# A change to a kernel

A Trainium2 kernel in raw Bass. Each change is traced through the code before it is run; then its result is given, and at the end why.

## The inputs

From the reference program:

~~~python
D_MODEL = 1024
BATCH = 1
SEQ = 512
DEPTH = 1
MEM_TOKENS = 256
D_FF = 2816
NORM_EPS = 1e-6
GDN_HEADS = 4
GDN_HEAD_DIM = 128
GDN_WIDTH = GDN_HEADS * GDN_HEAD_DIM
GDN_CONV = 4
GDN_CHUNK = 64
MOBA_HEADS = 4
MOBA_HEAD_DIM = 64
MOBA_WIDTH = MOBA_HEADS * MOBA_HEAD_DIM
MOBA_BLOCK = 256
MOBA_TOPK = 3
MOBA_Q_BLOCK = 128
MEM_HEADS = 4
MEM_HEAD_DIM = 64
MEM_WIDTH = MEM_HEADS * MEM_HEAD_DIM
D_MIX = GDN_WIDTH + MOBA_WIDTH + MEM_WIDTH
IN_SPLITS = (GDN_WIDTH, GDN_WIDTH, GDN_WIDTH, GDN_WIDTH, GDN_HEADS, GDN_HEADS,
             MOBA_WIDTH, MOBA_WIDTH, MOBA_WIDTH, MEM_WIDTH)
kernel_name = "hymba_gdn_moba_macaron_layer"
_drawn_inputs = setup_inputs
def setup_inputs(seed: int = 0) -> dict:
    key = jax.random.key(seed)
    ks = jax.random.split(key, 24)
    f32 = jnp.float32
    L = DEPTH
    d_in = sum(IN_SPLITS)
    def dense(k, fan_in, fan_out):
        return jax.random.normal(k, (L, fan_in, fan_out), f32) * fan_in ** -0.5
    def gain(k, n):
        return 1.0 + 0.02 * jax.random.normal(k, (L, n), f32)
    dt = jnp.exp(jax.random.uniform(ks[8], (L, GDN_HEADS), f32, math.log(1e-3), math.log(1e-1)))
    return {
        "x": jax.random.normal(ks[0], (BATCH, SEQ, D_MODEL), f32),
        "mem": jax.random.normal(ks[1], (BATCH, MEM_TOKENS, D_MODEL), f32),
        "ffn1_norm": gain(ks[2], D_MODEL),
        "ffn1_w_gate": dense(ks[3], D_MODEL, D_FF),
        "ffn1_w_up": dense(ks[4], D_MODEL, D_FF),
        "ffn1_w_down": dense(ks[5], D_FF, D_MODEL),
        "mix_norm": gain(ks[6], D_MODEL),
        "w_in": dense(ks[7], D_MODEL, d_in),
        "gdn_conv_w": jax.random.normal(ks[9], (L, GDN_CONV, 3 * GDN_WIDTH), f32) * GDN_CONV ** -0.5,
        "gdn_a_log": jnp.log(jax.random.uniform(ks[10], (L, GDN_HEADS), f32, 1.0, 16.0)),
        "gdn_dt_bias": dt + jnp.log(-jnp.expm1(-dt)),
        "gdn_out_norm": gain(ks[11], GDN_HEAD_DIM),
        "moba_q_norm": gain(ks[12], MOBA_HEAD_DIM),
        "moba_k_norm": gain(ks[13], MOBA_HEAD_DIM),
        "mem_norm": gain(ks[14], D_MODEL),
        "w_mem_kv": dense(ks[15], D_MODEL, 2 * MEM_WIDTH),
        "mem_q_norm": gain(ks[16], MEM_HEAD_DIM),
        "mem_k_norm": gain(ks[17], MEM_HEAD_DIM),
        "w_out": dense(ks[18], D_MIX, D_MODEL),
        "ffn2_norm": gain(ks[19], D_MODEL),
        "ffn2_w_gate": dense(ks[20], D_MODEL, D_FF),
        "ffn2_w_up": dense(ks[21], D_MODEL, D_FF),
        "ffn2_w_down": dense(ks[22], D_FF, D_MODEL),
    }
def setup_inputs(seed=0):
    import zlib
    import numpy as np
    out = dict(_drawn_inputs(seed))
    spreads = {}
    factors = {'ffn1_norm': 5.773,
     'mix_norm': 4.022,
     'gdn_out_norm': 20.352,
     'moba_q_norm': 196.241,
     'moba_k_norm': 144.86,
     'mem_norm': 32.981,
     'mem_q_norm': 27.458,
     'mem_k_norm': 33.616,
     'ffn2_norm': 34.517}
    for name, (base, spread) in spreads.items():
        noise = np.random.default_rng([zlib.crc32(name.encode()), seed]).standard_normal(out[name].shape)
        drawn = base * np.exp(spread * noise) if base else spread * noise
        out[name] = __import__('jax').numpy.asarray(drawn.astype(out[name].dtype))
    for name, factor in factors.items():
        out[name] = (out[name] * factor).astype(out[name].dtype)
    return out
~~~

## The kernel

This version passes the check below. Parts that the changes do not touch are left out, as marked.

~~~python
from contextlib import ExitStack
import concourse.bass as bass
from concourse import mybir
F32 = mybir.dt.float32
F32R = mybir.dt.float32r
ALU = mybir.AluOpType
ACT = mybir.ActivationFunctionType
AX = mybir.AxisListType
P = 128
T = 512
NC_ = T // P
D = 1024
KD = D // P
M = 256
MC = M // P
FG = 2816 // 256
H = 4
DH = 64
EPS = 1e-6
SCALE = DH ** -0.5
LEVELS = 7
SLOPES = [2.0 ** (-8.0 * (h + 1) / H) for h in range(H)]
# ... lines 23 to 34 stand in the diff
HALF = T // 2
# ... lines 36 to 46 stand in the diff
C_SEL = C_REL + T
C_N = C_SEL + 2
# ... lines 49 to 55 left out
def build(nc, stream, fast_stream, x_in, mem_in, ab_in, small_in, const_in, out):
    with ExitStack() as ctx:
# ... lines 58 to 79 left out
        raw, _, _ = place("raw", [P, RAW, 2048])
# ... lines 81 to 125 left out
        two = 2 * one
# ... lines 127 to 139 left out
        gbuf, _, nxt = place("gbuf", [P, 2, T], at=mid)
        hhi, _, nxt = place("hhi", [P, 4, T], F32R, at=nxt)
        hlo, _, nxt2 = place("hlo", [P, 4, T], F32R, at=nxt)
# ... lines 143 to 161 left out
        EIGHT = 2 * K2 * HALF * 4
# ... lines 163 to 167 left out
        raw_down = [place(f"raw_down{f}", [P, 2048], at=(kt_at + EIGHT, dec_at)[f])[0] for f in range(2)]
# ... lines 169 to 195 left out
        def places(pos, n):
            while n:
                at = (PIECE // 128 + pos) % SLOTS
                m = min(n, SLOTS - at)
                yield at * PIECE, m * PIECE
                pos, n = pos + m, n - m
# ... lines 202 to 208 stand in the diff
            return {T_B11: x_block(f, 0, 0), T_1: tt[f][T_1][2][:], T_3: x_block(f, 0, 1), T_2: tt[f][T_2][2][:],
                    T_B21: x_block(f, 1, 0), T_4: tt[f][T_4][2][:], T_B22: x_block(f, 1, 1)}[j]
        def quarters(tiles, b, i):
            q = tiles[:, 2 * b:2 * b + 2, :].rearrange("p a (l t) -> p (a l) t", l=2)
            return q[:, 0::3, :] if i == 0 else q[:, 1:3, :]
        def two(i):
            return gbuf[:, i, :].rearrange("p (l t) -> p l t", l=2)
# ... lines 216 to 232 left out
        gain_ready, cv_raw = sem("gain_ready"), sem("cv_raw")
        x_sem = [sem(f"x_in{i}") for i in range(NP)]
        raw_in = [sem(f"raw_in{i}") for i in range(RAW)]
        w_hi, w_lo, w_used = sem("w_hi"), sem("w_lo"), sem("w_used")
        fast_in = [sem(f"fast_in{g}") for g in range(3)]
        xn_ready, t_sum, t_hi, t_lo, t2_lo = (sem(n) for n in ("xn_ready", "t_sum", "t_hi", "t_lo", "t2_lo"))
        s_ready, f_hi, f_lo, f_down_lo, f_used = (
            sem(n) for n in ("s_ready", "f_hi", "f_lo", "f_down_lo", "f_used"))
# ... lines 241 to 248 left out
        ck_raw, ck_sq, rmk_ready, ckbc_ps, ck_ready = (
            sem(n) for n in ("ck_raw", "ck_sq", "rmk_ready", "ckbc_ps", "ck_ready"))
# ... lines 251 to 253 left out
        gate_done, gate_scaled, silu_done, up_done = (
            sem(n) for n in ("gate_done", "gate_scaled", "silu_done", "up_done"))
        silu_scaled, h_done, h_hi, h_lo = sem("silu_scaled"), sem("h_done"), sem("h_hi"), sem("h_lo")
# ... lines 257 to 310 left out
        def _(sp):
            def part(u, c0, c1, done):
                sp.dma_start(raw[:, u % RAW, c0:c1], stream[u:u + 1, :, c0:c1].rearrange("o p n -> (o p) n")
                             ).then_inc(done, 16)
            sp.dma_start(small[:], small_in).then_inc(small_sem, 16)
            for i in range(NP):
                k0, k1 = PIECES[i], PIECES[i + 1]
                part(0, 256 * k0, 256 * k1, w0_in[i] if i < NP - 1 else raw_in[0])
                sp.dma_start(x[:, k0:k1, :], x_in[:, k0:k1, :]).then_inc(x_sem[i], 16)
            part(1, 0, 1024, half_in[0])
            part(1, 1024, 2048, raw_in[1])
            for i in range(2):
                sp.dma_start(memx[:, 4 * i:4 * i + 4, :], mem_in[:, 4 * i:4 * i + 4, :]).then_inc(mem_sems[i], 16)
            sp.wait_ge(w_lo, 1)
            part(2, 0, 1024, half_in[1])
            part(2, 1024, 2048, raw_in[0])
            sp.dma_start(cst[:, 0:C_LEV], const_in[:, 0:C_LEV]).then_inc(cst_in, 16)
            sp.dma_start(cst[:, C_SEL:C_N], const_in[:, C_SEL:C_N]).then_inc(cst_in, 16)
            sp.wait_ge(w_lo, 2)
            part(3, 0, 1024, half_in[2])
            part(3, 1024, 2048, raw_in[1])
            sp.dma_start(abr[:], ab_in).then_inc(ab_sem, 16)
            sp.dma_start(cst[:, C_LEV:C_SEL], const_in[:, C_LEV:C_SEL]).then_inc(masks_in, 16)
            def unit(u):
                sp.dma_start(raw[:, u % RAW, :], stream[u:u + 1, :, :].rearrange("o p n -> (o p) n")
                             ).then_inc(raw_in[u % RAW], 16)
            def fast(f, i, g):
                n = (3 * FAST + 1) * f + 3 * i + g
                sp.dma_start(raw_of(f, g), fast_stream[n:n + 1, :, :].rearrange("o p n -> (o p) n")
                             ).then_inc(fast_in[g], 16)
            def ffn_units(f):
# ... lines 342 to 355 stand in the diff
                sp.dma_start(raw_of(f, 2), fast_stream[n:n + 1, :, :].rearrange("o p n -> (o p) n")
                             ).then_inc(fast_in[2], 16)
            for u in range(EARLY, U_IN):
                sp.wait_ge(w_lo, u + 1 - RAW)
                unit(u)
# ... lines 361 to 367 stand in the diff
            ffn_units(1)
            for d in range(KD):
                sp.wait_ge(x_added, 2 * KD * FG - KD + d + 1)
                sp.dma_start(out[:, d, :], x[:, d, :]).then_inc(out_done, 16)
            sp.wait_ge(out_done, 16 * KD)
        @block.gpsimd
        def _(pool):
            def split(u):
                pool.wait_ge(w_hi, u + 1)
                nc.gpsimd.tensor_tensor(wlo[:, u % RING, :], raw[:, u % RAW, :],
                                        whi[:, u % RING, :].bitcast(F32), ALU.subtract).then_inc(w_lo, 1)
            nc.gpsimd.memset(warm[:].bitcast(F32), 0.0).then_inc(warm_ready, 1)
            pool.wait_ge(w_lo, EARLY)
            def piece_low(f, i, q):
# ... lines 382 to 385 left out
                pos = BODY * i + q
                pool.wait_ge(f_hi, (BODY * FAST + 4) * f + pos + 1)
                for ring_at, n in places(pos, 1):
                    nc.gpsimd.tensor_tensor(in_ring(wlo, ring_at, n), whole[:, PIECE * at:PIECE * (at + 1)],
                                            in_ring(whi, ring_at, n).bitcast(F32), ALU.subtract).then_inc(f_lo, 1)
            def ffn_low(f):
                for i in range(FAST):
                    for q in range(POOLED):
                        piece_low(f, i, q)
                        if i == 0 and q == 3:
                            pool.wait_ge(t_hi, 7 * f + T_2 + 1)
                            pool.wait_ge(t_sum, 4 * f + 4)
# ... lines 398 to 402 left out
            def masks(pair, l):
                if l == 0:
                    pool.wait_ge(at_ready, 4 * pair + 4)
                    if pair == 1:
                        pool.wait_ge(w_used, U_OUT)
# ... lines 408 to 432 left out
            for u in range(U_OUT + 2, UNITS):
                split(u)
            ffn_low(1)
        @block.scalar
        def _(act):
# ... lines 438 to 445 stand in the diff
            def sqrt(n, width, c0=0):
                act.wait_ge(mean_ready, n + 1)
                A.activation(root[:, c0:c0 + width], msq_[:, c0:c0 + width], ACT.Sqrt).then_inc(root_ready, 1)
            def x_parts(stage, gain, ready, unit=None):
                for d in range(KD):
                    if d == 3 and unit is not None:
                        weight_hi(unit)
# ... lines 453 to 455 left out
            def part_hi(u, c0, c1, landed, count, done):
                act.wait_ge(landed, count)
                A.activation(whi[:, u % RING, c0:c1], raw[:, u % RAW, c0:c1], ACT.Copy).then_inc(done, 1)
            def x_high(stage, gain, d):
                A.activation(x_hi[stage][:, d, :], x[:, d, :], ACT.Copy, scale=col(gain + d)).then_inc(a_hi, 1)
# ... lines 461 to 475 left out
            A.activation(gain_qk[:, 0:1], col(S_MQ), ACT.Copy, scale=col(S_MK)).then_inc(gain_ready, 1)
            A.activation(gain_qk[:, 1:2], col(S_CQ), ACT.Copy, scale=col(S_CK)).then_inc(gain_ready, 1)
            for d in range(KD):
                x_square(0, d)
            for i in range(2):
                act.wait_ge(mem_sems[i], 16)
                for k in range(4 * i, 4 * i + 4):
                    A.activation(memhi[:, k, :], memx[:, k, :], ACT.Copy, scale=col(S_GMEM + k)).then_inc(mem_hi, 1)
            part_hi(2, 0, 1024, half_in[1], 16, piece_hi)
            part_hi(2, 1024, 2048, raw_in[0], 32, w_hi)
            act.wait_ge(w_used, 1)
# ... lines 487 to 490 left out
            A.activation(abhi[:], abr[:], ACT.Copy).then_inc(ab_hi, 1)
            sqrt(0, NC_)
            weight_hi(4)
            act.wait_ge(ck_ps, 2)
            for c in range(MC):
                A.activation(ck_rows[:, c, :], psum[4 + c][:, 0:M], ACT.Copy).then_inc(ck_raw, 1)
# ... lines 497 to 508 stand in the diff
                elif j in (T_1, T_3, T_2):
                    act.wait_ge(t_sum, 4 * f + j)
                elif j == T_4:
# ... lines 512 to 522 stand in the diff
                    g = 2 if q >= 14 else 0 if q in (0, 1, 2, 3, 8, 9, 10) else 1
                    src, at = {0: ("raw", 3), 1: ("sum", 0), 4: ("raw", 3), 5: ("sum", 0), 8: ("raw", 0), 10: ("sum", 3),
                               11: ("raw", 0), 13: ("sum", 3), 14: ("raw", 0)}[q]
                    if src == "raw":
                        act.wait_ge(fast_in[g], 16 * ((FAST + (g == 2)) * f + i + 1))
                    else:
# ... lines 529 to 537 stand in the diff
                    act.wait_ge(f_used, USED * f + last - SLOTS + 2)
                whole = raw_of(f, g) if src == "raw" else sums[f][g][:]
                c0 = PIECE * at
                for ring_at, m in places(pos, n):
                    A.activation(in_ring(whi, ring_at, m), whole[:, c0:c0 + m], ACT.Copy).then_inc(f_hi, m // PIECE)
                    c0 += m
            def p6_copy(f, i, g):
                n = 2 * (FAST * f + i) + g
                act.wait_ge(four_done, n + 1)
                A.activation(p6[:, g, :], psum[2 * g][:, HALF:T], ACT.Copy).then_inc(p6_sb, 1)
# ... lines 548 to 561 stand in the diff
                        pieces_high(f, 0, 8, 2)
                    pieces_high(f, i, 10, 1)
                    pieces_high(f, i, 11, 2)
                    pieces_high(f, i, 13, 1)
                    p6_copy(f, i, 0)
                    pieces_high(f, i, 14, 4)
                    if i < FAST - 1:
                        pieces_high(f, i + 1, 0, 1)
                    p6_copy(f, i, 1)
                    fast_silu(f, i, 0)
                    if i < FAST - 1:
                        pieces_high(f, i + 1, 1, 3)
# ... lines 574 to 602 stand in the diff
            def qk_square(q):
                act.wait_ge(qkv_ready, q + 1)
                if q == 4:
                    act.wait_ge(qk_turned, 1)
                A.activation(sqk[:, q % 4, :], qkv[:, q, :], ACT.Square).then_inc(sqk_ready, 1)
            def qk_row_copy(g):
                act.wait_ge(qk_rows, g + 1)
                A.activation(sqk[:, 0, :], psum[6][:], ACT.Copy).then_inc(qk_row_sb, 1)
            x_parts(1, S_GM, lambda d: act.wait_ge(x_added, KD * (FG - 1) + d + 1))
            for n in range(6):
                weight_hi(U_IN + n + 2)
                if n == 0:
                    sqrt(1, NC_)
                    sqrt(2, MC)
                    sqrt(3, 4 * MC)
                for q in (2 * n, 2 * n + 1):
# ... lines 619 to 622 left out
                    elif q == 5:
# ... lines 624 to 635 left out
            def att_row_copy():
                act.wait_ge(att_summed, 1)
                A.activation(sqa[:, 2, :], psum[7][:], ACT.Copy).then_inc(att_row_sb, 1)
# ... lines 639 to 648 left out
            def prep_values(c):
                act.wait_ge(prep_ps[4], c + 1)
                for h in range(H):
                    A.activation(qkv[:, 8 + h, c * P:(c + 1) * P], heads(PREP_BANKS[c][2])[:, h, :],
                                 ACT.Copy, scale=gcol(G_IRK, h, c)).then_inc(bv_ready, 1)
            def level_copy(pair, l):
                act.wait_ge(y_ps, n_y(pair, l) + 1)
                if l < LAST:
                    for e in range(2):
                        A.activation(ty[pair][:, :, M + P * e:M + P * (e + 1)],
                                     psum[Y_BANKS[e]][:, 0:M].rearrange("p (j t) -> p j t", j=2),
                                     ACT.Copy).then_inc(y_sb, 1)
                    A.activation(ty[pair][:, :, 0:M], psum[T_BANK][:, :].rearrange("p (j t) -> p j t", j=2),
                                 ACT.Copy).then_inc(y_sb, 1)
                else:
                    y = ty[pair][half[1], :, :].rearrange("p j t -> p (j t)")[:, 0:T]
                    A.activation(y, psum[Y_BANKS[0]][half[1], :], ACT.Copy).then_inc(y_sb, 1)
                    for r in reversed(half):
                        A.activation(xt[r, 2 * pair:2 * pair + 2, :, r], pairs_of(T_BANK)[r, :, :, :],
                                     ACT.Copy).then_inc(y_sb, 1)
# ... lines 669 to 677 left out
            def mem_copy(p):
                act.wait_ge(pt_ps, p + 1)
                A.activation(mem_ptr[:], psum[TURN_BANKS[0]][:, :].rearrange("p (e b t) -> p e b t", e=2, b=MC),
                             ACT.Copy).then_inc(pt_sb, 1)
# ... lines 682 to 851 left out
            for h in range(H):
# ... lines 853 to 855 left out
                A.activation(ahi[:, h, :], qkv[:, 8 + h, :], ACT.Copy).then_inc(y_hi, 1)
            weight_hi(U_OUT + 3)
            weight_hi(U_OUT + 4)
            x_parts(2, S_G2, lambda d: act.wait_ge(xo_added, d + 1), U_OUT + 5)
# ... lines 860 to 882 stand in the diff
            V = nc.vector
# ... lines 884 to 891 left out
            def rsqrt(n, width, dst, done, c0=0):
# ... lines 893 to 898 left out
                V.scalar_tensor_tensor(out=dst, in0=t, scalar=1.5, in1=i0, op0=ALU.add,
                                       op1=ALU.mult).then_inc(done, 1)
# ... lines 901 to 905 left out
            def sum_tiles(sq, done):
                link(V.tensor_tensor(sq[:, 0:4, :], sq[:, 0:4, :], sq[:, 4:8, :], ALU.add))
                link(V.tensor_tensor(sq[:, 0:2, :], sq[:, 0:2, :], sq[:, 2:4, :], ALU.add))
                V.tensor_tensor(sq[:, 0, :], sq[:, 0, :], sq[:, 1, :], ALU.add).then_inc(done, 1)
# ... lines 910 to 949 left out
            def part_lo(u, c0, c1, split, count, done):
                dve.wait_ge(split, count)
                V.tensor_tensor(wlo[:, u % RING, c0:c1], raw[:, u % RAW, c0:c1],
                                whi[:, u % RING, c0:c1].bitcast(F32), ALU.subtract).then_inc(done, 1)
# ... lines 954 to 994 left out
            def ck_scale():
                dve.wait_ge(ck_raw, MC)
                rows = ck_rows[:].rearrange("p c (h d) -> p (c h) d", h=H)
                V.tensor_tensor(rows, rows, rmk[:].rearrange("p c h -> p (c h)").unsqueeze(2).broadcast_to(
                    [P, MC * H, DH]), ALU.mult).then_inc(rmk_ready, 2)
# ... lines 1000 to 1002 left out
                                ALU.mult).then_inc(ck_ready, 1)
# ... lines 1004 to 1016 stand in the diff
                for a in range(2):
# ... lines 1018 to 1026 stand in the diff
                for k in range(KD):
                    V.scalar_tensor_tensor(out=x_norm[f][:, k, :], in0=x[:, k, :], scalar=col(gain + k), in1=rbc[:],
                                           op0=ALU.mult, op1=ALU.mult).then_inc(xn_ready, 1)
            def t_total(f, j):
                n = 4 * f
                if j == T_1:
                    dve.wait_ge(xn_ready, KD * f + KD)
                    a, b, n = x_block(f, 0, 0), x_block(f, 0, 1), n
# ... lines 1035 to 1041 stand in the diff
                if n:
                    dve.wait_ge(t_sum, n)
                V.tensor_tensor(t_source(f, j), a, b, ALU.subtract).then_inc(t_sum, 1)
            def t_low(f, j):
                dve.wait_ge(t_hi, 7 * f + j + 1)
                V.tensor_tensor(tt[f][j][1][:], t_source(f, j), tt[f][j][0][:].bitcast(F32),
                                ALU.subtract).then_inc(t_lo, 1)
            def weight_sums(f, i, g):
                r, s_ = raw_of(f, g), sums[f][g]
                dve.wait_ge(fast_in[g], 16 * (FAST * f + i + 1))
                if i > 0:
                    dve.wait_ge(f_lo, POOLED * (FAST * f + i - 1) + (11, 14)[g])
                elif g == 1:
                    dve.wait_ge(t_lo, 6 * f + 3)
                    dve.wait_ge(t_sum, 4 * f + 3)
                link(V.tensor_tensor(s_[:, 0:2 * PIECE], r[:, PIECE:3 * PIECE], r[:, 2 * PIECE:4 * PIECE], ALU.add))
                V.tensor_tensor(s_[:, 2 * PIECE:3 * PIECE], s_[:, 0:PIECE], r[:, 3 * PIECE:4 * PIECE],
                                ALU.add).then_inc(s_ready, 1)
                dve.wait_ge(s_ready, 4 * (FAST * f + i) + 2 * g + 1)
                V.tensor_tensor(s_[:, 3 * PIECE:4 * PIECE], s_[:, 2 * PIECE:3 * PIECE], r[:, 0:PIECE],
                                ALU.add).then_inc(s_ready, 1)
# ... lines 1063 to 1069 stand in the diff
                ins.then_inc(f_down_lo, 1)
            def combine(f, i, g):
# ... lines 1072 to 1077 left out
            def fix(f, i, g):
                n = 2 * (FAST * f + i) + g
                yb = psum[2 * g + 1]
                dve.wait_ge(y_bank_done, n + 1)
# ... lines 1082 to 1098 stand in the diff
                V.scalar_tensor_tensor(out=x[:, d, :], in0=psum[4 + d % 4][:], scalar=0.5, in1=x[:, d, :],
                                       op0=ALU.mult, op1=ALU.add).then_inc(x_added, 1)
            def ffn(f):
                d0 = KD * FG * f
                gate_scale(f, 0)
                if f == 0:
# ... lines 1105 to 1107 left out
                    dve.wait_ge(ck_raw, MC)
                    dve.wait_ge(ck_sq, MC)
                    for c in range(MC):
                        V.tensor_copy(cv[:, c, :], psum[4 + c][:, M:2 * M]).then_inc(cv_raw, 1)
                    link(V.tensor_reduce(rmk[:].rearrange("p c h -> p (c h)"),
# ... lines 1113 to 1150 stand in the diff
            for d in range(KD):
                ffn_add(KD * (FG - 1), d)
# ... lines 1153 to 1549 left out
        def _(pe):
# ... lines 1551 to 1564 left out
            def x_stats(stage):
                pe.wait_ge(sum_ready, stage + 1)
                for c in range(NC_):
                    i = E.matmul(psum[STAT_BANKS[stage][0]][:, c:c + 1], x_sq[stage][:, 0, c * P:(c + 1) * P], ones[:, 0:1],
                                 start=True, stop=True)
                    if c == 0 and stage > 0:
                        i.then_inc(w_used, 1)
# ... lines 1572 to 1581 left out
            def spread_pair(bank, c0, two, used=False):
                for e in range(2):
                    i = E.matmul(psum[bank][e * DH:(e + 1) * DH, c0:c0 + P], two[:, e:e + 1].broadcast_to([P, DH]),
                                 ident, start=True, stop=True)
                    if used and e == 0:
                        i.then_inc(w_used, 1)
# ... lines 1588 to 1593 left out
            def mem_keys_values():
                for k in range(KD):
# ... lines 1596 to 1599 left out
                    if k % 4 == 2:
                        pe.wait_ge(w_lo, U_MEM + 1 + k // 4)
# ... lines 1602 to 1621 left out
            def up_tile(u, a, bank, done, free=None, used=False, stage=0):
                if free is not None:
                    pe.wait_ge(*free)
                for k in range(KD):
                    i = split_product(psum[bank][:], wparts(u, k, a * P, P, 256),
                                      (x_hi[stage][:, k, :], x_lo[stage][:, k, :]), k, KD - 1, used=used and k == 0)
                return i.then_inc(done, 1)
            def down(u, b, free):
                for d in range(KD):
                    if free + d - 3 > 0:
                        pe.wait_ge(x_added, free + d - 3)
                    for k in range(2):
                        i = split_product(psum[4 + d % 4][:], wparts(u, k, d * P, P, D),
                                          (hhi[:, 2 * b + k, :], hlo[:, 2 * b + k, :]), k, 1,
                                          used=d == 0 and k == 0)
                    i.then_inc(down_done, 1)
            def fast_down(f, pos, b, free):
                for d in range(KD):
                    if free + d - 3 > 0:
                        pe.wait_ge(x_added, free + d - 3)
                    for k in range(2):
                        (at, _), = places(pos + d // 4 * 2 + k, 1)
# ... lines 1644 to 1650 stand in the diff
                pe.wait_ge(f_lo, POOLED * (FAST * f + i) + q + 1)
                if i == 0:
                    if j == T_2:
                        pe.wait_ge(t2_lo, f + 1)
                    else:
                        pe.wait_ge(t_lo, 6 * f + (j if j > T_2 else j + 1))
                (at, _), = places(BODY * i + q, 1)
                hi, lo, _ = tt[f][j]
                for k in range(K2):
                    w = tuple(in_ring(part, at + k * P, P) for part in (whi, wlo))
                    for m, (a, b) in enumerate(((w[0], hi), (w[0], lo), (w[1], hi))):
# ... lines 1662 to 1664 left out
                        if k == 0 and m == 0:
                            ins.then_inc(f_used, 2 if fresh else 1)
                if done is not None:
                    ins.then_inc(done, 1)
# ... lines 1669 to 1680 left out
            def first_pair(u, bank, done):
                for k in range(KD):
                    if u == U_FIRST:
# ... lines 1684 to 1686 left out
                        if k == PIECES[NP - 1]:
                            pe.wait_ge(w_lo, 1)
# ... lines 1689 to 1691 left out
                    elif k == 4:
                        pe.wait_ge(w_lo, 2)
                    for a in range(2):
# ... lines 1695 to 1697 left out
                        if k == KD - 1:
                            i.then_inc(done, 1)
            def ffn(f, stage):
                n0, u0, d0 = 2 * FG * f, U_FFN[f], KD * FG * f
# ... lines 1702 to 1710 left out
                else:
                    pe.wait_ge(w_lo, u0 + 1)
# ... lines 1713 to 1717 left out
                    i.then_inc(gate_done, 1)
                    up_tile(u0, 1, 1, gate_done, stage=stage)
                    pe.wait_ge(w_lo, u0 + 2)
                    for k in range(KD):
                        if k == KD // 2:
                            x_sums(stage)
                        i = split_product(psum[2][:], wparts(u0 + 1, k, 0, P, 256),
                                          (x_hi[stage][:, k, :], x_lo[stage][:, k, :]), k, KD - 1,
# ... lines 1726 to 1761 stand in the diff
                    pe.wait_ge(w_lo, U_IN + n + 1)
                if k0 == 0 and q >= 4:
                    pe.wait_ge(p_evac, q - 3 if q < 12 else q - 1 if q < 24 else q)
                for k in range(k0, k1):
                    i = split_product(psum[in_bank(q)][:], wparts(U_IN + n, k, a * P, P, 256),
# ... lines 1767 to 1771 left out
            def mv_part(c, k0, k1):
                q = 12 + c
                if k0 == 0:
                    pe.wait_ge(w_lo, U_IN + 7)
# ... lines 1776 to 1807 left out
            for n in range(6):
                pe.wait_ge(w_lo, U_IN + n + 1)
# ... lines 1810 to 2262 left out
            pe.wait_ge(w_lo, U_OUT + 2)
# ... lines 2264 to 2287 left out
            for d in range(4, KD):
                if d % 2 == 0:
                    pe.wait_ge(w_lo, U_OUT + d // 2 + 1)
# ... lines 2291 to 2313 left out
def columns(w, start, n):
    return w[:, start:start + n].reshape(KD, P, n).transpose(1, 0, 2).reshape(P, KD * n)
def kernel(**inputs):
    import numpy as np
    import concourse.bacc as bacc
# ... lines 2319 to 2326 stand in the diff
            return np.stack([b[1, :, :, 0], b[1, :, :, 1], b[0, :, :, 1], b[0, :, :, 0]]).transpose(2, 0, 1, 3).reshape(
                P, 2 * D)
# ... lines 2329 to 2335 stand in the diff
    starts = [2824, 2056, 2312, 1536, 1792]
    mv_ab = np.concatenate([w_in[:, 2568:2824], w_in[:, 2048:2056]], axis=1).reshape(KD, P, MV)
    mv_unit = np.zeros((P, 2048), np.float32)
    mv_unit[:, :(KD - 1) * MV] = mv_ab[:KD - 1].transpose(1, 0, 2).reshape(P, (KD - 1) * MV)
    first = ffn_units(a["ffn1_w_gate"][0], a["ffn1_w_up"][0], a["ffn1_w_down"][0])
    units = first[:2] + [w_kv[DH * 8 * i:DH * 8 * (i + 1)].reshape(4, P, 2 * M).transpose(1, 0, 2).reshape(P, 8 * M)
                         for i in range(2)] + first[2:]
    units += [columns(w_in, 256 * i, 256) for i in range(6)] + [mv_unit]
# ... lines 2344 to 2370 left out
~~~

## The check

Each version is built for the chip and then run in the instruction-level simulator with its race detector on. The run must end, and the outputs must be finite and agree with the reference within bounds. A version can fail by a data race, a semaphore race, a deadlock, NaN or inf, wrong values, a read of memory that it has not written, or a refusal by the build. The simulator fills memory that was never written with NaN and refuses most reads of bytes that still belong to an earlier tile.

## Change 1, to the kernel above

~~~diff
--- before.py
+++ after.py
@@ -23,12 +23,12 @@
 U_FIRST, U_MEM = 0, 2
 PIECES = [0, 2, 4, 6, 8]
 NP = len(PIECES) - 1
-U_IN = 7
+U_IN = 10
 MV = 256 + 8
 U_OUT = U_IN + 12
 U_FFN = [0, U_OUT + 4]
 U_SECOND = [4, U_FFN[1] + 2]
-UNITS = U_SECOND[1] + 3
+UNITS = U_SECOND[1] + 6
 RAW = 2
 RING = 3
 EARLY = 4
@@ -36,11 +36,13 @@
 K2 = KD // 2
 PIECE = 512
 SLOTS = RING * 4
-FAST = FG - 2
+CLASSIC = 3
+FAST = FG - CLASSIC
 BODY = 18
 POOLED = 14
 USED = BODY * FAST + 3
-(T_B11, T_1, T_3, T_2, T_B21, T_4, T_B22) = range(7)
+LAST_DOWN = BODY * FAST + 4
+(T_B11, T_1, T_3, T_2, T_B21, T_B22, T_4) = range(7)
 C_ID, C_UP, C_ONE, C_NEG, C_LEV = 0, P, 2 * P, 3 * P, 4 * P
 C_IDC = C_LEV + (LEVELS - 1) * DH
 C_REL = C_IDC + DH
@@ -202,7 +204,7 @@
         def in_ring(parts, at, n):
             return parts[:].rearrange("p s n -> p (s n)")[:, at:at + n]
         def raw_of(f, g):
-            return raw_down[f][:] if g == 2 else raw[:, (U_SECOND[f] + 1 + g) % RAW, :]
+            return raw_down[f][:] if g == 2 else raw[:, g, :]
         def x_block(f, j, l):
             return x_norm[f][:, K2 * j:K2 * (j + 1), HALF * l:HALF * (l + 1)]
         def t_source(f, j):
@@ -342,14 +344,15 @@
                 for i in range(FAST):
                     for g in range(2):
                         if i == 0:
-                            sp.wait_ge(w_lo, U_SECOND[f] + 2 + g)
+                            sp.wait_ge(w_lo, U_SECOND[f] + 5 + g)
                         else:
                             sp.wait_ge(f_lo, POOLED * (FAST * f + i - 1) + (11, 14)[g])
                         fast(f, i, g)
                     if i > 0:
                         sp.wait_ge(f_down_lo, (FAST + 1) * f + i)
                     elif f == 0:
-                        sp.wait_ge(t_lo, 6)
+                        sp.wait_ge(t_lo, 5)
+                        sp.wait_ge(t_sum, 4)
                     fast(f, i, 2)
                 sp.wait_ge(f_down_lo, (FAST + 1) * f + FAST)
                 n = (3 * FAST + 1) * f + 3 * FAST
@@ -361,7 +364,7 @@
             ffn_units(0)
             for u in range(U_IN, UNITS):
                 if u < U_IN + RAW:
-                    sp.wait_ge(f_lo, POOLED * (FAST - 1) + (11, 14)[u - U_IN])
+                    sp.wait_ge(f_lo, POOLED * (FAST - 1) + (11, 14)[u % RAW])
                 else:
                     sp.wait_ge(w_lo, u + 1 - RAW)
                 unit(u)
@@ -438,8 +441,10 @@
             A = nc.scalar
             def weight_hi(u):
                 act.wait_ge(raw_in[u % RAW], u // RAW * 16 + 16)
-                if u in (U_IN, U_IN + 1):
-                    act.wait_ge(f_used, USED + (-4, 0)[u - U_IN])
+                if u == U_IN:
+                    act.wait_ge(f_used, BODY * (FAST - 1) + 11)
+                elif u == U_IN + 1:
+                    act.wait_ge(w_used, U_IN)
                 elif u >= RING:
                     act.wait_ge(w_used, u + 1 - RING)
                 A.activation(whi[:, u % RING, :], raw[:, u % RAW, :], ACT.Copy).then_inc(w_hi, 1)
@@ -497,12 +502,12 @@
                 A.activation(mksq[:, c, :], psum[4 + c][:, 0:M], ACT.Square).then_inc(ck_sq, 1)
             def silu_scaled_gate(f, unit):
                 for a in range(2):
-                    act.wait_ge(gate_scaled, 4 * f + 2 * unit + a + 1)
+                    act.wait_ge(gate_scaled, 2 * CLASSIC * f + 2 * unit + a + 1)
                     A.activation(gbuf[:, a, :], gbuf[:, a, :], ACT.Silu).then_inc(silu_done, 1)
             def hidden_high(f, unit):
                 for a in range(2):
                     act.wait_ge(h_done, 2 * FG * f + 2 * unit + a + 1)
-                    A.activation(hhi[:, 2 * unit + a, :], gbuf[:, a, :], ACT.Copy).then_inc(h_hi, 1)
+                    A.activation(hhi[:, 2 * (unit % 2) + a, :], gbuf[:, a, :], ACT.Copy).then_inc(h_hi, 1)
             def t_high(f, j):
                 if j == T_B11:
                     act.wait_ge(xn_ready, KD * f + K2)
@@ -512,11 +517,12 @@
                     act.wait_ge(t_sum, 4 * f + 4)
                 else:
                     act.wait_ge(xn_ready, KD * f + KD)
-                    act.wait_ge(w_used, U_SECOND[f] + 2)
+                    act.wait_ge(w_used, U_SECOND[f] + 5)
                 A.activation(tt[f][j][0][:], t_source(f, j), ACT.Copy).then_inc(t_hi, 1)
             def pieces_high(f, i, q, n):
                 pos = BODY * i + q
                 if i == FAST:
+                    pos = LAST_DOWN
                     g, src, at = 2, "raw", 0
                     act.wait_ge(fast_in[2], 16 * ((FAST + 1) * f + FAST + 1))
                 else:
@@ -529,9 +535,9 @@
                         act.wait_ge(s_ready, 4 * (FAST * f + i) + 2 * g + (1 if at == 0 else 2))
                 last = pos + n - 1
                 if last < 4:
-                    act.wait_ge(w_used, U_SECOND[f] + 1)
+                    act.wait_ge(w_used, U_SECOND[f] + 4)
                 elif last < 8:
-                    act.wait_ge(w_used, U_SECOND[f] + 2)
+                    act.wait_ge(w_used, U_SECOND[f] + 5)
                 elif last < SLOTS:
                     act.wait_ge(f_used, USED * f + 1)
                 else:
@@ -548,14 +554,14 @@
             def fast_silu(f, i, e):
                 if e == 0:
                     act.wait_ge(x_bank_done, 2 * (FAST * f + i) + 1)
-                    act.wait_ge(h_lo, 2 * FG * f + 2 * (i + 2))
+                    act.wait_ge(h_lo, 2 * FG * f + 2 * (i + CLASSIC))
                 else:
                     act.wait_ge(y_fixed, 2 * (FAST * f + i) + 1)
                 A.activation(gbuf[:, e, :], psum[e][:], ACT.Silu).then_inc(silu_done, 1)
             def fast_hidden_high(f, i):
                 for e in range(2):
-                    act.wait_ge(h_done, 2 * FG * f + 2 * (i + 2) + e + 1)
-                    A.activation(quarters(hhi, i % 2, e), two(e), ACT.Copy).then_inc(h_hi, 1)
+                    act.wait_ge(h_done, 2 * FG * f + 2 * (i + CLASSIC) + e + 1)
+                    A.activation(quarters(hhi, (i + CLASSIC) % 2, e), two(e), ACT.Copy).then_inc(h_hi, 1)
             def ffn_bodies(f):
                 for i in range(FAST):
                     if i == 0:
@@ -574,29 +580,37 @@
                     fast_silu(f, i, 1)
                     if i < FAST - 1:
                         pieces_high(f, i + 1, 4, 1)
-                        pieces_high(f, i + 1, 5, 3)
                     else:
                         pieces_high(f, FAST, 0, 4)
                     fast_hidden_high(f, i)
                     if i < FAST - 1:
+                        pieces_high(f, i + 1, 5, 3)
                         pieces_high(f, i + 1, 8, 2)
-            weight_hi(5)
-            silu_scaled_gate(0, 0)
-            hidden_high(0, 0)
-            weight_hi(6)
-            t_high(0, T_B11)
-            t_high(0, T_1)
-            t_high(0, T_3)
-            pieces_high(0, 0, 0, 1)
-            silu_scaled_gate(0, 1)
-            pieces_high(0, 0, 1, 3)
-            hidden_high(0, 1)
-            t_high(0, T_2)
-            t_high(0, T_B21)
-            pieces_high(0, 0, 4, 1)
-            pieces_high(0, 0, 5, 3)
-            t_high(0, T_4)
-            t_high(0, T_B22)
+            def ffn_start(f):
+                v = U_SECOND[f]
+                weight_hi(v + 1)
+                silu_scaled_gate(f, 0)
+                hidden_high(f, 0)
+                weight_hi(v + 2)
+                weight_hi(v + 3)
+                t_high(f, T_B11)
+                t_high(f, T_1)
+                t_high(f, T_3)
+                silu_scaled_gate(f, 1)
+                weight_hi(v + 4)
+                hidden_high(f, 1)
+                weight_hi(v + 5)
+                pieces_high(f, 0, 0, 1)
+                pieces_high(f, 0, 1, 3)
+                silu_scaled_gate(f, 2)
+                t_high(f, T_2)
+                pieces_high(f, 0, 4, 1)
+                t_high(f, T_B21)
+                t_high(f, T_B22)
+                t_high(f, T_4)
+                pieces_high(f, 0, 5, 3)
+                hidden_high(f, 2)
+            ffn_start(0)
             ffn_bodies(0)
             weight_hi(U_IN)
             weight_hi(U_IN + 1)
@@ -860,23 +874,7 @@
             weight_hi(U_SECOND[1])
             act.wait_ge(mean_ready, 9)
             A.activation(x_sq[2][:, 4, :], psum[STAT_BANKS[2][1]][:], ACT.Sqrt).then_inc(root_ready, 1)
-            weight_hi(U_SECOND[1] + 1)
-            silu_scaled_gate(1, 0)
-            hidden_high(1, 0)
-            weight_hi(U_SECOND[1] + 2)
-            t_high(1, T_B11)
-            t_high(1, T_1)
-            t_high(1, T_3)
-            pieces_high(1, 0, 0, 1)
-            silu_scaled_gate(1, 1)
-            pieces_high(1, 0, 1, 3)
-            hidden_high(1, 1)
-            t_high(1, T_2)
-            t_high(1, T_B21)
-            pieces_high(1, 0, 4, 1)
-            pieces_high(1, 0, 5, 3)
-            t_high(1, T_4)
-            t_high(1, T_B22)
+            ffn_start(1)
             ffn_bodies(1)
         @block.vector
         def _(dve):
@@ -1004,13 +1002,13 @@
             def gate_scale(f, unit):
                 n = 2 * FG * f + 2 * unit
                 for a in range(2):
-                    dve.wait_ge(gate_done, 4 * f + 2 * unit + a + 1)
+                    dve.wait_ge(gate_done, 2 * CLASSIC * f + 2 * unit + a + 1)
                     if n >= 2:
                         dve.wait_ge(h_hi, n + a - 1)
                         dve.wait_ge(h_lo, n + a - 1)
                     V.tensor_tensor(gbuf[:, a, :], psum[a][:], rbc[:], ALU.mult).then_inc(gate_scaled, 1)
-            def hidden(f, unit):
-                n, c = 2 * FG * f + 2 * unit, 4 * f + 2 * unit
+            def hidden(f, unit, low=True):
+                n, c = 2 * FG * f + 2 * unit, 2 * CLASSIC * f + 2 * unit
                 for a in range(2):
                     dve.wait_ge(silu_done, n + a + 1)
                     V.tensor_tensor(gbuf[:, a, :], gbuf[:, a, :], rbc[:], ALU.mult).then_inc(silu_scaled, 1)
@@ -1018,9 +1016,13 @@
                     dve.wait_ge(up_done, c + a + 1)
                     dve.wait_ge(silu_scaled, c + a + 1)
                     V.tensor_tensor(gbuf[:, a, :], psum[2 + a][:], gbuf[:, a, :], ALU.mult).then_inc(h_done, 1)
+                if low:
+                    hidden_low(f, unit)
+            def hidden_low(f, unit):
+                n, b = 2 * FG * f + 2 * unit, 2 * (unit % 2)
                 for a in range(2):
                     dve.wait_ge(h_hi, n + a + 1)
-                    V.tensor_tensor(hlo[:, 2 * unit + a, :], gbuf[:, a, :], hhi[:, 2 * unit + a, :].bitcast(F32),
+                    V.tensor_tensor(hlo[:, b + a, :], gbuf[:, a, :], hhi[:, b + a, :].bitcast(F32),
                                     ALU.subtract).then_inc(h_lo, 1)
             def normalize(f):
                 gain = (S_G1, S_G2)[f]
@@ -1035,7 +1037,7 @@
                 elif j == T_3:
                     a, b, n = x_block(f, 0, 1), x_block(f, 1, 1), n + 1
                 elif j == T_2:
-                    dve.wait_ge(w_used, U_SECOND[f] + 2)
+                    dve.wait_ge(w_used, U_SECOND[f] + 5)
                     a, b, n = x_block(f, 0, 0), x_block(f, 0, 1), n + 2
                 else:
                     a, b, n = x_block(f, 1, 0), t_source(f, T_2), n + 3
@@ -1063,7 +1065,7 @@
             def down_low(f, i):
                 dve.wait_ge(f_hi, (BODY * FAST + 4) * f + BODY * i + (BODY if i < FAST else 4))
                 c0 = 0
-                for ring_at, m in places(BODY * i + (14 if i < FAST else 0), 4):
+                for ring_at, m in places(BODY * i + 14 if i < FAST else LAST_DOWN, 4):
                     ins = V.tensor_tensor(in_ring(wlo, ring_at, m), raw_down[f][:, c0:c0 + m],
                                           in_ring(whi, ring_at, m).bitcast(F32), ALU.subtract)
                     c0 += m
@@ -1082,17 +1084,18 @@
                 V.tensor_tensor(yb[:, 0:HALF], yb[:, 0:HALF], u2[:, g, :], ALU.subtract)
                 V.tensor_tensor(yb[:, HALF:T], yb[:, HALF:T], u2[:, g, :], ALU.add).then_inc(y_fixed, 1)
             def fast_hidden(f, i):
-                n = 2 * FG * f + 2 * (i + 2)
                 for e in range(2):
-                    dve.wait_ge(silu_done, n + e + 1)
+                    dve.wait_ge(silu_done, 2 * FG * f + 2 * (i + CLASSIC) + e + 1)
                     if e == 0:
                         dve.wait_ge(x_bank_done, 2 * (FAST * f + i) + 2)
                     else:
                         dve.wait_ge(y_fixed, 2 * (FAST * f + i) + 2)
                     V.tensor_tensor(gbuf[:, e, :], psum[2 + e][:], gbuf[:, e, :], ALU.mult).then_inc(h_done, 1)
+            def fast_hidden_low(f, i):
+                b = (i + CLASSIC) % 2
                 for e in range(2):
-                    dve.wait_ge(h_hi, n + e + 1)
-                    V.tensor_tensor(quarters(hlo, i % 2, e), two(e), quarters(hhi, i % 2, e).bitcast(F32),
+                    dve.wait_ge(h_hi, 2 * FG * f + 2 * (i + CLASSIC) + e + 1)
+                    V.tensor_tensor(quarters(hlo, b, e), two(e), quarters(hhi, b, e).bitcast(F32),
                                     ALU.subtract).then_inc(h_lo, 1)
             def ffn_add(before, d):
                 dve.wait_ge(down_done, before + (d + 1))
@@ -1113,38 +1116,57 @@
                                          mksq[:].rearrange("p c (h d) -> p (c h) d", h=H), AX.X, ALU.add))
                 hidden(f, 0)
                 normalize(f)
+                gate_scale(f, 1)
                 t_total(f, T_1)
                 t_total(f, T_3)
                 t_low(f, T_B11)
-                gate_scale(f, 1)
                 t_low(f, T_1)
+                ffn_add(d0, 0)
+                ffn_add(d0, 1)
+                hidden(f, 1, low=False)
+                for d in range(2, KD):
+                    ffn_add(d0, d)
+                hidden_low(f, 1)
                 t_low(f, T_3)
                 weight_sums(f, 0, 0)
-                hidden(f, 1)
+                gate_scale(f, 2)
                 t_total(f, T_2)
-                for d in range(K2):
-                    ffn_add(d0, d)
+                weight_sums(f, 0, 1)
+                ffn_add(d0 + KD, 0)
+                ffn_add(d0 + KD, 1)
                 t_total(f, T_4)
-                for d in range(K2, KD):
-                    ffn_add(d0, d)
-                weight_sums(f, 0, 1)
-                for j in (T_B21, T_4, T_B22):
-                    t_low(f, j)
+                hidden(f, 2, low=False)
+                ffn_add(d0 + KD, 2)
+                ffn_add(d0 + KD, 3)
+                t_low(f, T_B21)
+                ffn_add(d0 + KD, 4)
+                ffn_add(d0 + KD, 5)
+                t_low(f, T_B22)
+                ffn_add(d0 + KD, 6)
+                ffn_add(d0 + KD, 7)
+                t_low(f, T_4)
+                hidden_low(f, 2)
                 for i in range(FAST):
+                    before = d0 + KD * (i + CLASSIC - 1)
                     combine(f, i, 0)
                     if i < FAST - 1:
                         weight_sums(f, i + 1, 0)
+                    down_low(f, i)
                     combine(f, i, 1)
-                    down_low(f, i)
                     fix(f, i, 0)
+                    fix(f, i, 1)
+                    fast_hidden(f, i)
+                    ffn_add(before, 0)
+                    ffn_add(before, 1)
+                    fast_hidden_low(f, i)
+                    ffn_add(before, 2)
+                    ffn_add(before, 3)
                     if i < FAST - 1:
                         weight_sums(f, i + 1, 1)
-                    fix(f, i, 1)
-                    fast_hidden(f, i)
-                    if i == FAST - 1:
+                    else:
                         down_low(f, FAST)
-                    for d in range(KD):
-                        ffn_add(d0 + KD * (i + 1), d)
+                    for d in range(K2, KD):
+                        ffn_add(before, d)
                 dve.wait_ge(x_added, d0 + KD * (FG - 1))
             x_stat(0, 0)
             ffn(0)
@@ -1644,7 +1666,7 @@
                         at += d % 4 * P
                         i = split_product(psum[4 + d % 4][:], (in_ring(whi, at, P), in_ring(wlo, at, P)),
                                           (hhi[:, 2 * b + k, :], hlo[:, 2 * b + k, :]), k, 1,
-                                          count=(f_used, 1 if pos % BODY else 2) if d == 0 and k == 0
+                                          count=(f_used, 2 if pos == LAST_DOWN else 1) if d == 0 and k == 0
                                           else (f_used, 2) if d == 4 and k == 0 else None)
                     i.then_inc(down_done, 1)
             def seventh(f, i, q, j, bank, h, start, fresh, done=None):
@@ -1726,36 +1748,38 @@
                                           used=k == 0)
                     i.then_inc(up_done, 1)
                     up_tile(u0 + 1, 1, 3, up_done, stage=stage)
-                v = U_SECOND[f]
-                pe.wait_ge(w_lo, v + 1)
-                for a in range(2):
-                    up_tile(v, a, a, gate_done, (gate_scaled, 4 * f + a + 1), a == 0, stage)
-                pe.wait_ge(w_lo, v + 2)
-                for a in range(2):
-                    up_tile(v + 1, a, 2 + a, up_done, (h_done, n0 + a + 1), a == 0, stage)
-                pe.wait_ge(w_lo, v + 3)
-                pe.wait_ge(h_lo, n0 + 2)
-                if f == 0:
-                    pe.wait_ge(ck_raw, 2)
-                    pe.wait_ge(ck_sq, 2)
-                    pe.wait_ge(cv_raw, MC)
-                down(v + 2, 0, d0)
+                for n in range(1, CLASSIC):
+                    v, done = U_SECOND[f] + 3 * (n - 1), 2 * CLASSIC * f + 2 * n
+                    pe.wait_ge(w_lo, v + 1)
+                    for a in range(2):
+                        up_tile(v, a, a, gate_done, (gate_scaled, done - 1 + a), a == 0, stage)
+                    pe.wait_ge(w_lo, v + 2)
+                    for a in range(2):
+                        up_tile(v + 1, a, 2 + a, up_done, (h_done, n0 + 2 * n - 1 + a), a == 0, stage)
+                    pe.wait_ge(w_lo, v + 3)
+                    pe.wait_ge(h_lo, n0 + 2 * n)
+                    if f == 0 and n == 1:
+                        pe.wait_ge(ck_raw, 2)
+                        pe.wait_ge(ck_sq, 2)
+                        pe.wait_ge(cv_raw, MC)
+                    down(v + 2, (n - 1) % 2, d0 + KD * (n - 1))
                 for i in range(FAST):
+                    h = n0 + 2 * (i + CLASSIC)
                     if i == 0:
-                        pe.wait_ge(gate_scaled, 4 * f + 4)
+                        pe.wait_ge(gate_scaled, 2 * CLASSIC * (f + 1))
                     else:
-                        pe.wait_ge(silu_done, n0 + 2 * (i + 2))
+                        pe.wait_ge(silu_done, h)
                     first_four(f, i, 0)
-                    pe.wait_ge(h_done, n0 + 2 * (i + 2))
+                    pe.wait_ge(h_done, h)
                     first_four(f, i, 1)
                     last_three(f, i, 0)
                     last_three(f, i, 1)
                     pe.wait_ge(f_down_lo, (FAST + 1) * f + i + 1)
-                    pe.wait_ge(h_lo, n0 + 2 * (i + 2))
-                    fast_down(f, BODY * i + 14, (i + 1) % 2, d0 + KD * (i + 1))
+                    pe.wait_ge(h_lo, h)
+                    fast_down(f, BODY * i + 14, (i + CLASSIC - 1) % 2, d0 + KD * (i + CLASSIC - 1))
                 pe.wait_ge(f_down_lo, (FAST + 1) * (f + 1))
                 pe.wait_ge(h_lo, n0 + 2 * FG)
-                fast_down(f, BODY * FAST, (FG - 1) % 2, d0 + KD * (FG - 1))
+                fast_down(f, LAST_DOWN, (FG - 1) % 2, d0 + KD * (FG - 1))
             ffn(0, 0)
             def in_part(q, n, a, k0, k1):
                 if k0 == 0 and n >= 6:
@@ -2319,8 +2343,12 @@
     from concourse.bass_utils import run_bass_kernel_spmd
     a = {k: np.ascontiguousarray(v) for k, v in inputs.items()}
     def ffn_units(g, u, d):
-        down = d[:256].reshape(2, P, D).transpose(1, 0, 2).reshape(P, 2 * D)
-        return [columns(w, 256 * i, 256) for i in range(2) for w in (g, u)] + [down]
+        def down(i):
+            return d[256 * i:256 * (i + 1)].reshape(2, P, D).transpose(1, 0, 2).reshape(P, 2 * D)
+        units = [columns(w, 0, 256) for w in (g, u)]
+        for i in range(1, CLASSIC):
+            units += [columns(g, 256 * i, 256), columns(u, 256 * i, 256), down(i - 1)]
+        return units
     def fast_units(g, u, d):
         def blocks(w, i):
             b = w[:, 256 * i:256 * (i + 1)].reshape(2, K2, P, 2, P)
@@ -2329,7 +2357,7 @@
         def down(i):
             return d[256 * i:256 * (i + 1)].reshape(2, P, 2, 512).transpose(1, 2, 0, 3).reshape(P, 2 * D)
         units = []
-        for i in range(2, FG):
+        for i in range(CLASSIC, FG):
             units += [blocks(g, i), blocks(u, i), down(i - 1)]
         return units + [down(FG - 1)]
     w_in, w_out, w_kv = a["w_in"][0], a["w_out"][0], a["w_mem_kv"][0]
~~~

### Trace

1. Hunks in order.
 - Constants: `U_IN` 7→10, CLASSIC=3, FAST 9→8, LAST_DOWN=BODY*FAST+4=148, USED=147. T_4 and T_B22 swap indices. U_OUT=22, U_FFN[1]=26, U_SECOND=[4,28], UNITS=34.
 - `raw_of`: g is now the raw slot.
 - SP: `w_lo` waits become U_SECOND+5+g, the third fast load waits `t_lo` 5 and `t_sum` 4, and the refill waits use `u % RAW`.
 - `weight_hi`: new waits for units 10 and 11, on `f_used` and `w_used`.
 - ACT: gate counts, hhi parity, `pieces_high` position and waits, `ffn_start`.
 - DVE: split `hidden` and `hidden_low`, same for `fast_hidden`, new interleave with `ffn_add`.
 - PE: loop over two classic groups, LAST_DOWN, hidden parity.
 - Host: units repacked.

2. What does a `w_used` value mean? `up_tile` puts it on k==0 of a unit's first tile, and `down` on `d == 0 and k == 0`. Before unit 3 is split, ACT has `act.wait_ge(w_used, 1)`, which must free unit 0's slot. So in `ffn` value k is posted by the first matmul of unit k, when units below k are done (MATMULs complete in program order by the Trainium skill's tensor engine page). Units 4 to 9 bring it from 4 to 9. `t_total` T_2 waits U_SECOND+5=9, the start of down unit 9, when unit 8 no longer reads x_hi. This agrees.

3. First ring pieces. `places` gives slot (4+pos)%12. Positions 0-3 take slots 4-7, held by unit 7 (7%3=1). The wait is `w_used` 8, the start of unit 8. Positions 4-7 take 8-11, held by unit 8, with wait 9. Positions 8-11 take 0-3, held by unit 9; 8-10 wait for f_used 1, and 11, copied with 12, for f_used 2. All three are correct. For f=1, 28%3=1 gives the same phase.

4. `f_used` values. A body adds 14, then 1 at d==0 and 2 at d==4, reaching 17; the next body starts at 19 if its first `fresh` adds 2 (call lines are left out). After body 7 the value is 143. LAST_DOWN adds 2 and then 2, giving 147=USED. Its pieces 148-151 take slots (152)%12=8 to 11. The wait is 151-12+2=141, posted at position 140, after 136-139 (the former users of 8-11) are done. Correct.

5. Unit 10 takes ring slot 1, slots 4-7, last used by positions 132-135. The wait is 18*7+11=137, posted at position 136. Correct, and reachable without later ACT work.

6. Raw slots. Fast g=0 at i=0 replaces unit 8 in raw[0] after `w_lo` 9, and g=1 replaces unit 9 in raw[1] after 10. Unit 10 returns to raw[0] after f_lo 98+11, unit 11 to raw[1] after 98+14. `raw_in` for unit 10 needs 96: six even units 0,2,...,10. It fits.

7. Start-up order on ACT and DVE for f=0. ACT `weight_hi(7)` needs `w_used` 5, posted by the up tiles of unit 5. `weight_hi(8)` needs 6, posted by down 6, which needs h_lo 2 from DVE `hidden(f, 0)`. DVE `gate_scale(f, 1)` needs gate_done 4, from unit 4. `silu_scaled_gate(f, 1)` needs gate_scaled 4. DVE `hidden(f, 1, low=False)` gets silu_done 4, then ACT makes h_hi 4. Unit 7's tiles need gate_scaled 3 and 4: `done - 1 + a` with done=4. Unit 8's need h_done 3 and 4. Down 9 needs h_lo 4. No cycle here.

8. Does T_2 close a loop? DVE `t_total(f, T_2)` waits 9, so down 9 must start, with `w_lo` 10. ACT `weight_hi(9)` comes before the pieces and needs `w_used` 7, posted by unit 7. DVE has finished `hidden_low(f, 1)` before. The ACT piece sums 1-3 need `weight_sums(f, 0, 0)`, which precedes T_2. Free.

9. The swapped T order: the lows are B11,1,3,B21,B22,4. PE's `j if j > T_2` asks 4, 5 and 6, matching them. ACT highs come in index order 0,1,2,3,4,5,6. Consistent.

10. Hidden parity. Group 2 writes half 0, after down 6 has read group 0: unit 7 starts after down 6, and its gate feeds group 2. Fast group i=0 writes half 1; `fast_down` then reads (0+3-1)%2=0, group 2's half. The last reads (11-1)%2=0, where i=7 wrote (7+3)%2=0. Correct.

11. Body order: `down_low(f, i)` needs f_hi through q=17, and ACT issues those at `pieces_high(f, i, 14, 4)`, after p6_copy 0. Combine 1 now follows `down_low`. PE's banks do not wait on f_down_lo before the down products, and p6_copy 1 follows on ACT. No loop from the printed lines. Delayed q 5-7 of the next body come after `fast_hidden_high`, which only needs h_done, from `fast_hidden`. PE's `fast_down` i needs h_lo of the previous group. Free.

12. Unit 11: `elif u == U_IN + 1: act.wait_ge(w_used, U_IN)`. It must protect slots 8-11, held by the last down. For memory it is right. Who posts 10? At the end of `ffn(0, 0)` the value is 9 by step 2, since the fast path raises only `f_used`. Value 10 must come from PE work after the FFN.

13. That work, traced: `in_part` multiplies `x_hi[stage]` style operands of the mix stage, written on ACT by `x_high`. `x_stats(1)` also carries a `w_used` increment, but waits `sum_ready` 2, from squares of the new x. On ACT the order is `ffn_bodies(0)`, `weight_hi(U_IN)`, `weight_hi(U_IN + 1)`, then `x_parts(1, S_GM, ...)`. ACT is strict FIFO by the Trainium skill, so the wait at unit 11 stands in front of the code that makes the operands.

14. Could the value be one higher than step 2 says? Then the `w_used` 9 waits for T_2 and T_4 would be met at unit 8's start, while unit 8 reads x_hi; and `w_used` 1 would not free unit 0. The passing version needed only 7 after `x_parts(1)`, in `weight_hi(U_IN + 2)`, and guarded unit 8 by `f_used` USED, posted inside the FFN. The new wait moves this dependency ahead of `x_parts(1)`.

15. Left out: PE lines 1776-1807 and the body of `x_parts` (453-455). A PE instruction there that counts `w_used` without mix-stage x would break the cycle. The printed candidates are `in_part`, `x_stats` and `spread_pair`; the first two follow x_parts, and the third spreads per-token factors whose square roots likely come later on ACT too.

16. Weighing: ring, raw, parity and count changes hold. The cycle is ACT at unit 11 waiting for `w_used` 10, PE waiting for x_hi of the mix stage, that x_hi queued behind ACT's wait. It holds on every schedule unless an unseen mark exists. The forecast is a hang after the first FFN.

Verdict before the run: it deadlocks (chance of passing: 17 in 100).

### Result

The version deadlocked.

~~~text
DeadlockException: Deadlock detected!
simulate(): machine quiescent with 54 timeline(s) still parked — deadlock:
  core 0 I-1389: parked on SemWait { wait: SyncWait { sync_type: semaphore, id: 126, ant_name: Some("w_used"), wait_mode: sem_ge_imm, wait_value: Some(10), wait_reg: None }, receive_overhead_ns: 8 }
  core 0 I-280: parked on SemWait { wait: SyncWait { sync_type: semaphore, id: 125, ant_name: Some("w_lo"), wait_mode: sem_ge_imm, wait_value: Some(12), wait_reg: None }, receive_overhead_ns: 0 }
  core 0 I-2958: parked on SemWait { wait: SyncWait { sync_type: semaphore, id: 164, ant_name: Some("a_hi"), wait_mode: sem_ge_imm, wait_value: Some(9), wait_reg: None }, receive_overhead_ns: 7 }
[cut]
~~~

## Trying a fix

Steps 12 and 13 found it. I-1389 is ACT at `weight_hi(11)`, waiting for `w_used` 10; I-280 is SP before `unit(13)`, needing `w_lo` 12; I-2958 lacks `a_hi` 9, the first `x_high` of stage 1, queued behind I-1389. The message is cut after these.

~~~diff
--- before.py
+++ after.py
@@ -445,5 +445,5 @@
                     act.wait_ge(f_used, BODY * (FAST - 1) + 11)
                 elif u == U_IN + 1:
-                    act.wait_ge(w_used, U_IN)
+                    act.wait_ge(down_done, KD * FG)
                 elif u >= RING:
                     act.wait_ge(w_used, u + 1 - RING)
@@ -614,5 +614,4 @@
             ffn_bodies(0)
             weight_hi(U_IN)
-            weight_hi(U_IN + 1)
             def qk_square(q):
                 act.wait_ge(qkv_ready, q + 1)
@@ -623,5 +622,5 @@
                 act.wait_ge(qk_rows, g + 1)
                 A.activation(sqk[:, 0, :], psum[6][:], ACT.Copy).then_inc(qk_row_sb, 1)
-            x_parts(1, S_GM, lambda d: act.wait_ge(x_added, KD * (FG - 1) + d + 1))
+            x_parts(1, S_GM, lambda d: act.wait_ge(x_added, KD * (FG - 1) + d + 1), U_IN + 1)
             for n in range(6):
                 weight_hi(U_IN + n + 2)
~~~

`down_done` 88 ends all eleven downs, so slots 8-11 are free; `f_used` 147 would leave slots 10 and 11 being read. The last down needs `x_added` 84. Unit 11 now waits after three stage-1 parts, so DVE can likely reach add 3 even if its left-out lines interleave lows. Later left-out code, with `U_IN` changed from odd to even, remains the main risk; passing is more likely. Chance of passing: 77 in 100.

The patched version passed the check.

The run confirms that the new wait is met and that the simulator finds no race or wrong values; the patched version was not run on a chip. It cures the fault: `down_done` 88 depends on no work queued behind it. It gives up the change's `w_used` guard, and parts 3 to 7 of the mix stage now stand behind the last down. "the first `x_high` of stage 1" rested on left-out lines, as did the interleaved lows.

## Why change 1 failed

The deciding rule is from the code: a wait must not precede, on its own in-order queue, the work that its increment depends on. Before the change the second mix unit waited for `f_used` at `USED + 0`, posted inside the last down at `d == 4`. That down's pieces then began in slots 10 and 11, which its second half no longer read. A chip would hang too (not run), since the wait cannot be satisfied.

The trace in hindsight. The forecast was right, and steps 12 and 13 decided it. One detail of step 14 is false: the printed `w_used` 9 waits stand at `t_total` for T_2, at `t_high` for T_B21 and T_B22 and at `pieces_high` for positions 4 to 7, while T_4 has none of its own. Its conclusion holds.

Step 4 ("if its first `fresh` adds 2"), step 11 on PE's banks, step 13 on what `x_parts` issues and where `w_used` 10 is posted, and step 15 rested on left-out lines. The deadlock settles step 15's doubt: no unseen mark raises `w_used` to 10 in time. The patched version's pass agrees with the ring, raw and parity counts in the simulator.

To carry over. When a wait for a ring slot is switched to a different semaphore, find the instruction that posts the awaited value and check that nothing it depends on, directly or through other engines, comes later on the waiting engine's own queue.
